# A change to a kernel

A Trainium2 kernel in raw Bass. Each change is traced through the code before it is run; then its result is given, and at the end why.

## The inputs

From the reference program:

~~~python
D_MODEL = 1024
BATCH = 1
SEQ = 128
DEPTH = 2
DEC_BATCH = 1
DEC_SEQ = 256
PAST_LEN = 128
GRID_W = 64
N_Q_HEADS = 8
N_KV_HEADS = 2
GQA_GROUP = N_Q_HEADS // N_KV_HEADS
HEAD_DIM = 64
AXIS_DIM = HEAD_DIM // 2
ATTN_WIDTH = N_Q_HEADS * HEAD_DIM
KV_WIDTH = N_KV_HEADS * HEAD_DIM
ROPE_THETA = 10000.0
Q_BLOCK = 128
HGRN_HEADS = 4
HGRN_K = 128
HGRN_V = 128
HGRN_WIDTH = HGRN_HEADS * HGRN_K
HGRN_CHUNK = 64
N_EXPERTS = 16
N_GROUPS = 4
EXPERTS_PER_GROUP = N_EXPERTS // N_GROUPS
TOP_K = 2
D_FF = 512
EPS = 1e-6
IN_WIDTHS = (ATTN_WIDTH, KV_WIDTH, KV_WIDTH, HGRN_WIDTH, HGRN_WIDTH, HGRN_WIDTH, HGRN_WIDTH, HGRN_WIDTH, D_MODEL, D_MODEL)
IN_COLS = ATTN_WIDTH + 2 * KV_WIDTH + 5 * HGRN_WIDTH + 2 * D_MODEL
kernel_name = 'hybrid_gqa_hgrn2_moe_diffusion_step'
F32 = jnp.float32
_drawn_inputs = setup_inputs
def setup_inputs(seed: int = 0) -> dict:
    key = jax.random.key(seed)
    ks = jax.random.split(key, 32)
    def nrm(k, shape, scale=1.0):
        return jax.random.normal(k, shape, F32) * scale
    return {
        'x_prompt': nrm(ks[0], (BATCH, SEQ, D_MODEL)),
        'x_sample': nrm(ks[1], (DEC_BATCH, DEC_SEQ, D_MODEL)),
        'cache_k': nrm(ks[2], (DEC_BATCH, DEPTH, N_KV_HEADS, PAST_LEN, HEAD_DIM)),
        'cache_v': nrm(ks[3], (DEC_BATCH, DEPTH, N_KV_HEADS, PAST_LEN, HEAD_DIM)),
        'state_fwd': nrm(ks[4], (DEC_BATCH, DEPTH, HGRN_HEADS, HGRN_K, HGRN_V), 0.5),
        'state_bwd': nrm(ks[5], (DEC_BATCH, DEPTH, HGRN_HEADS, HGRN_K, HGRN_V), 0.5),
        'c': nrm(ks[6], (DEC_BATCH, D_MODEL)),
        'c_ctx': nrm(ks[7], (D_MODEL,)),
        'norm1_w': 1.0 + nrm(ks[8], (DEPTH, D_MODEL), 0.02),
        'norm2_w': 1.0 + nrm(ks[9], (DEPTH, D_MODEL), 0.02),
        'w_mod': nrm(ks[10], (DEPTH, D_MODEL, 6 * D_MODEL), 0.5 * D_MODEL ** -0.5),
        'b_mod': nrm(ks[11], (DEPTH, 6 * D_MODEL), 0.02),
        'w_in': nrm(ks[12], (DEPTH, D_MODEL, IN_COLS), D_MODEL ** -0.5),
        'q_norm_w': 1.0 + nrm(ks[13], (DEPTH, HEAD_DIM), 0.02),
        'k_norm_w': 1.0 + nrm(ks[14], (DEPTH, HEAD_DIM), 0.02),
        'hgrn_lb_fwd': 1.0 + nrm(ks[15], (DEPTH, HGRN_WIDTH), 0.1),
        'hgrn_lb_bwd': 1.0 + nrm(ks[16], (DEPTH, HGRN_WIDTH), 0.1),
        'hgrn_norm_w': 1.0 + nrm(ks[17], (DEPTH, HGRN_V), 0.02),
        'w_br_attn': nrm(ks[18], (DEPTH, ATTN_WIDTH, D_MODEL), ATTN_WIDTH ** -0.5),
        'w_br_hgrn': nrm(ks[19], (DEPTH, HGRN_WIDTH, D_MODEL), HGRN_WIDTH ** -0.5),
        'w_out': nrm(ks[20], (DEPTH, D_MODEL, D_MODEL), D_MODEL ** -0.5),
        'w_router': nrm(ks[21], (D_MODEL, N_EXPERTS), D_MODEL ** -0.5),
        'b_router': nrm(ks[22], (N_EXPERTS,), 0.01),
        'w_exp_gate': nrm(ks[23], (DEPTH, N_EXPERTS, D_MODEL, D_FF), D_MODEL ** -0.5),
        'w_exp_up': nrm(ks[24], (DEPTH, N_EXPERTS, D_MODEL, D_FF), D_MODEL ** -0.5),
        'w_exp_down': nrm(ks[25], (DEPTH, N_EXPERTS, D_FF, D_MODEL), D_FF ** -0.5),
    }
def setup_inputs(seed=0):
    import zlib
    import numpy as np
    out = dict(_drawn_inputs(seed))
    spreads = {}
    factors = {'cache_k': 3.142,
     'state_fwd': 8.0,
     'state_bwd': 8.0,
     'norm1_w': 2.798,
     'q_norm_w': 8.0,
     'k_norm_w': 2.86,
     'hgrn_norm_w': 4.239}
    for name, (base, spread) in spreads.items():
        noise = np.random.default_rng([zlib.crc32(name.encode()), seed]).standard_normal(out[name].shape)
        drawn = base * np.exp(spread * noise) if base else spread * noise
        out[name] = __import__('jax').numpy.asarray(drawn.astype(out[name].dtype))
    for name, factor in factors.items():
        out[name] = (out[name] * factor).astype(out[name].dtype)
    return out
~~~

## The kernel

This version passes the check below. Parts that the changes do not touch are left out, as marked.

~~~python
from contextlib import ExitStack
import numpy as np
import concourse.bass as bass
from concourse import mybir
F32 = mybir.dt.float32
I32 = mybir.dt.int32
U8 = mybir.dt.uint8
ALU = mybir.AluOpType
ACT = mybir.ActivationFunctionType
AX = mybir.AxisListType
P = 128
D = 1024
KC = D // P
NT = 3
# ... lines 15 to 17 left out
HH, HK = 4, 128
SEG = HH * NT
# ... lines 20 to 30 left out
MODS = 12
MOD_FIRST = 4
MOD_BEHIND = {"hq": 4, "ff": 6, "fb": 8, "i": 10}
MOD_LEV = 12
MOD_LATE = 20
MIX_UNITS = [[("mod", m) for m in range(MOD_FIRST)]
             + [("q", 0), ("kv", 0)]
             + [u for kind, m in MOD_BEHIND.items() for u in ((kind, 0), ("mod", m), ("mod", m + 1))]
             + [("g", 0), ("ga", 0), ("ga", 1)] + [("mod", m) for m in range(MOD_LEV, MOD_LATE)]
             + [("wba", 0), ("gh", 0), ("gh", 1), ("wbh", 0), ("wo", 0), ("wo", 1)]
             + [("mod", m) for m in range(MOD_LATE, DEPTH * MODS)]]
MIX_UNITS += [[u for u in MIX_UNITS[0] if u[0] != "mod"]] * (DEPTH - 1)
MIX_SLOTS = 4
NU = [len(u) for u in MIX_UNITS]
UNIT_NO = [{u: n for n, u in enumerate(units)} for units in MIX_UNITS]
LAST_GROUP = {"q": NT - 1, "kv": NT - 1, "hq": HH - 1, "ff": HH - 1, "fb": HH - 1, "i": NT - 1, "g": NT - 1,
              "wba": KC - 1, "wbh": KC - 1}
def last_group(unit):
    kind, i = unit
    if kind == "mod":
        return unit
    if kind in ("ga", "gh"):
# ... lines 53 to 57 left out
COL0 = {("q", 0): 0, ("kv", 0): 512, ("hq", 0): 768, ("ff", 0): 1280, ("fb", 0): 1792, ("i", 0): 2304,
        ("g", 0): 2816, ("ga", 0): 3328, ("ga", 1): 3840, ("gh", 0): 4352, ("gh", 1): 4864}
def mod_groups(first, last):
    return [(kind, m + i) for m in range(first, last, 2) for kind in ("mod", "ms") for i in range(2)]
GROUPS = [[("mod", m) for m in range(MOD_FIRST)]
          + [("q", t) for t in range(NT)] + [("kv", t) for t in range(NT)]
          + [g for kind, m in MOD_BEHIND.items()
             for g in [(kind, i) for i in range(NT if kind == "i" else HH)] + mod_groups(m, m + 2)]
          + [("g", t) for t in range(NT)] + [("ga", j) for j in range(KC)] + mod_groups(MOD_LEV, MOD_LATE)
          + [("wba", j) for j in range(KC)]
          + [(k, j) for j in range(KC) for k in ("gh", "wbh")]
          + [("wo", n) for n in range(2 * NT)] + mod_groups(MOD_LATE, DEPTH * MODS)]
GROUPS += [[g for g in GROUPS[0] if g[0] not in ("mod", "ms")]] * (DEPTH - 1)
ALL_GROUPS = [(L, g) for L in range(DEPTH) for g in GROUPS[L]]
GROUP_NO = {lg: n for n, lg in enumerate(ALL_GROUPS)}
ATT_STEPS = 4 * NT
# ... lines 74 to 81 stand in the diff
Y0 = 16 * (MAX_EXTRA * BLK // P) // 3
V0 = 3
C_ID, C_TRI, C_ONE, C_IOTA, C_E64, C_OB, C_BEFORE, C_COS, C_SIN, C_SEL = 0, 128, 256, 384, 448, 464, 480, 496, 624, 752
NCONST = 784
def shape_constants():
# ... lines 87 to 100 left out
    ang = np.concatenate([ar, ar, ac, ac], 1)
    sign = np.tile(np.repeat([-1.0, 1.0], 16), 2).astype(np.float32)
    for t in range(2):
        c[:, C_COS + HD * t:C_COS + HD * (t + 1)] = np.cos(ang[t * P:(t + 1) * P])
# ... lines 105 to 116 stand in the diff
    mod_scr = nc.dram_tensor("mod_scr", [DEPTH, 2, 6 * D], F32, kind="Internal").ap()
    y_scr = nc.dram_tensor("y_scr", [YROWS, D], F32, kind="Internal").ap()
    with ExitStack() as ctx:
        def sb(name, shape, dt=F32):
# ... lines 121 to 129 left out
        gen = sb("gen", [P, 9240])
        const = sb("const", [P, NCONST])
        masks = sb("masks", [P, LEV_STEPS, P], U8)
# ... lines 133 to 144 left out
        dec = sb("dec", [P, 2, SEG])
# ... lines 146 to 154 left out
        S = ring[:, 4:6, :].rearrange("p a b -> p (a b)")
# ... lines 156 to 162 left out
        PT = S[:, 7168:7936].rearrange("p (u k) -> p u k", u=2)
        AT = S[:, 1536:3072].rearrange("p (s t) -> p s t", s=SEG)
        E = [S[:, 3072:4608], S[:, 4608:6144]]
        orow = E[1].rearrange("p (t c) -> p t c", t=NT)
# ... lines 167 to 172 stand in the diff
        kg = [gen[:, 1536:3072], gen[:, 3072:4608]]
        Cflat = [gen[:, 4608:6156], gen[:, 6156:7704]]
        Cs = [c.rearrange("p (s t) -> p s t", s=SEG) for c in Cflat]
        v_rows = gen[:, 7704:9240].rearrange("p (t c) -> p t c", t=NT)
        recT = qh.rearrange("p (h t) -> p h t", h=HH)
        kdT = [c[:, 0:1024].rearrange("p (b c) -> p b c", b=2) for c in Cflat]
        St_out = kg[0][:, 0:1024].rearrange("p (d h v) -> p d h v", d=2, h=HH)
        St2 = kg[1][:, 0:1024].rearrange("p (d h v) -> p d h v", d=2, h=HH)
        mergedT = hrow[:, :, :].rearrange("p t c -> p (t c)").rearrange("p (j t) -> p j t", j=KC)
        gs = E[0][:, 0:768].rearrange("p (b t) -> p b t", b=2)
        wo_tmp = W[0][:, 0:1024].rearrange("p (b c) -> p b c", b=2)
        off = [0]
        def g(n):
            off[0] += n
            assert off[0] <= 9240 - 512 * (DEPTH * MODS - MOD_LATE)
# ... lines 188 to 210 left out
        masks32 = S[:, 0:LEV_STEPS * P].bitcast(I32)
# ... lines 212 to 261 left out
        at_outv = sem("at_outv")
# ... lines 263 to 266 left out
        C_ready = sem("C_ready")
# ... lines 268 to 270 left out
        lv_D = sem("lv_D")
        lv_E = sem("lv_E")
        lv_W = sem("lv_W")
        lv_mm = sem("lv_mm")
        lv_mask = sem("lv_mask")
        fin_D = sem("fin_D")
        fin_E = sem("fin_E")
        fin_W = sem("fin_W")
        kd_T = sem("kd_T")
        kd_Tv = sem("kd_Tv")
# ... lines 281 to 364 left out
        def _(sp):
# ... lines 366 to 373 left out
            def unit(L, name):
                s = UNIT_NO[L][name] % MIX_SLOTS
                kind, i = name
                dst = ring[:, s, :].rearrange("p (k n) -> p k n", k=KC)
                if kind == "mod":
                    c0 = 512 * (i % MODS)
                    src = a["w_mod"][i // MODS].rearrange("(k p) n -> p k n", p=P)[:, :, c0:c0 + 512]
                elif kind == "wba" or kind == "wbh":
                    dst = ring[:, s, :].rearrange("p (k n) -> p k n", k=4)
                    src = a["w_br_attn" if kind == "wba" else "w_br_hgrn"][L].rearrange("(k p) n -> p k n", p=P)
                elif kind == "wo":
                    src = a["w_out"][L].rearrange("(k p) n -> p k n", p=P)[:, :, 512 * i:512 * (i + 1)]
                else:
                    width = 256 if kind == "kv" else 512
                    c0 = COL0[name]
                    dst = dst[:, :, 0:width]
                    src = a["w_in"][L].rearrange("(k p) n -> p k n", p=P)[:, :, c0:c0 + width]
                sp.dma_start(dst, src).then_inc(landed[s], 16)
            def expert(L, e, s0, part):
                if part < 2:
                    src = a[("w_exp_gate", "w_exp_up")[part]][L, e, :, :].rearrange("(k p) n -> p k n", p=P)
                    dst = ring[:, s0 + part, :].rearrange("p (k n) -> p k n", k=KC)
                else:
                    src = a["w_exp_down"][L, e, :, :].rearrange("(k p) n -> p k n", p=P)
                    dst = ring[:, s0 + part, :].rearrange("p (k n) -> p k n", k=4)
                return sp.dma_start(dst, src).then_inc(landed[s0 + part], 16)
# ... lines 400 to 446 left out
        def _(pool):
# ... lines 448 to 452 left out
            def load_norm(L, which):
                src = a[("norm1_w", "norm2_w")[which]][L:L + 1, :]
                pool.dma_start(nw[:, :], src.broadcast_to([P, D])).then_inc(nw_in, 16)
            def load_mod(L, v, dst, s):
                for cnd in range(2):
                    src = mod_scr[L, cnd:cnd + 1, v * D:(v + 1) * D]
                    pool.dma_start(modb[:, dst, cnd, :], src.broadcast_to([P, D])).then_inc(s, 16)
# ... lines 460 to 470 left out
            for n, (dst, name, w) in enumerate(((qnw, "q_norm_w", HD), (knw, "k_norm_w", HD), (hnw, "hgrn_norm_w", HK))):
                for L in range(DEPTH):
                    pool.dma_start(dst[:, L, :], a[name][L:L + 1, :].broadcast_to([P, w])).then_inc(small_in, 16)
            pool.dma_start(wr[:, :, :], a["w_router"].rearrange("(k p) e -> p k e", p=P)).then_inc(small_in, 16)
            pool.dma_start(br[:, :], a["b_router"].rearrange("(a e) -> a e", a=1).broadcast_to([P, NE])).then_inc(small_in, 16)
            pool.dma_start(masks32, a["masks"]).then_inc(small_in, 16)
            for L in range(DEPTH):
# ... lines 478 to 484 left out
                for d, n in enumerate(("state_fwd", "state_bwd")):
                    pool.dma_start(St[:, d, :, :], a[n][0, L].rearrange("h k v -> k h v")).then_inc(ctx_in, 16)
                load_norm(L, 1)
                for n in range(2 * NT):
# ... lines 489 to 498 left out
                    if t > 0:
# ... lines 500 to 509 left out
                                                      bc(sin[:, :, b, :], [P, heads, 2, 16], 1), ALU.mult)
                        link(last)
                        last = pool.tensor_tensor(x, A, B, ALU.add)
                    if not isq:
# ... lines 514 to 542 stand in the diff
                    pool.wait_ge(mod_stored[b], mods_stored(MOD_LATE if L == 0 else DEPTH * MODS))
                load_mod(L, 2, 2, gate_in)
                pool.wait_ge(group, gno(L, ("wba", KC - 1)) + 1)
                pool.wait_ge(o_mm, NT * (L + 1))
# ... lines 547 to 565 left out
        def _(act):
# ... lines 567 to 572 left out
            for i, r in enumerate(range(NE * BLK, YROWS, P)):
# ... lines 574 to 578 left out
            act.activation(lbe[:, 1:3, :], lbe[:, 1:3, :], ACT.Exp).then_inc(lb_ready, 1)
# ... lines 580 to 582 left out
            def mod_copy(m):
                ps = sync_group(0, ("mod", m))
                if 2 <= m < MOD_FIRST + 2:
                    act.wait_ge(mod_bc, min(m - 1, MOD_FIRST))
                elif MOD_FIRST + 2 <= m < MOD_LATE:
                    act.wait_ge(mod_stored[m % 2], mods_stored(m - m % 2))
                act.copy(mod_parts(m), ps).then_inc(mod_evac, 1)
            def mod_store(m):
                ps = sync_group(0, ("ms", m))
                act.copy(mod_parts(m)[0:32, :], ps[0:32, :]).then_inc(ms_evac, 1)
                act.wait_ge(ms_evac, m - MOD_FIRST + 1)
                for cnd in range(2):
                    dst = mod_scr[m // MODS, cnd:cnd + 1, 512 * (m % MODS):512 * (m % MODS + 1)]
                    act.dma_start(dst, mod_parts(m)[16 * cnd:16 * cnd + 1, :]).then_inc(mod_stored[m % 2], 16)
            def mods_behind(L, kind):
                if L == 0:
                    m = MOD_BEHIND[kind]
                    mod_copy(m)
                    mod_copy(m + 1)
                    mod_store(m)
                    mod_store(m + 1)
            def norm(L, which):
                for t in range(NT):
# ... lines 606 to 612 left out
                    elif t == 0:
# ... lines 614 to 616 left out
                if L == 0 and which == 1:
                    mod_copy(MOD_LATE)
                    mod_copy(MOD_LATE + 1)
# ... lines 620 to 623 left out
            def att(L, k):
                if k < ATT_STEPS:
                    nk = P if k % NT == 0 else 3 * P
                    c0 = 80 + 8 * (k % 2)
                    act.wait_ge(at_max, ATT_STEPS * L + k + 1)
                    if k >= 2:
                        act.wait_ge(at_PT, ATT_STEPS * L + k - 1)
                    for u in range(2):
                        act.activation(prob[:, k % 2, u, 0:nk], bank[2 + u][:, 0:nk], ACT.Exp,
                                       bias=stat[:, c0 + 2 + u:c0 + 3 + u], scale=float(HD) ** -0.5,
                                       accum_out=stat[:, c0 + 4 + u:c0 + 5 + u]).then_inc(at_exp, 1)
                if 1 <= k <= ATT_STEPS:
                    nk = P if (k - 1) % NT == 0 else 3 * P
                    act.wait_ge(at_PT, ATT_STEPS * L + k)
                    if k >= 2:
# ... lines 639 to 647 stand in the diff
                        mod_copy(m)
                norm(L, 0)
                for h in range(HH - 1):
                    sync_group(L, ("hq", h))
                    act.activation(qh[:, h * TOK:(h + 1) * TOK], bank[gno(L, ("hq", h)) % 2][:, 0:TOK],
# ... lines 653 to 662 left out
                act.activation(qh[:, (HH - 1) * TOK:HH * TOK], ps[:, 0:TOK], ACT.Sigmoid).then_inc(sig_done, 1)
# ... lines 664 to 667 left out
                for d, kind in enumerate(("ff", "fb")):
                    for h in range(HH):
                        ps = sync_group(L, (kind, h))
                        act.activation(kg[d][:, h * TOK:(h + 1) * TOK], ps[:, 0:TOK],
# ... lines 672 to 677 left out
                    else:
                        act.wait_ge(C_ready, 2 * L + 1)
                    act.activation(scratch, kg[d], ACT.Ln).then_inc(ln_done, 1)
# ... lines 681 to 684 left out
                mods_behind(L, "i")
                for t in range(NT):
                    ps = sync_group(L, ("g", t))
# ... lines 688 to 721 stand in the diff
                    act.dma_start(dst, St_out[:, d, :, :]).then_inc(st_stored, 16)
                for t in range(NT):
                    act.wait_ge(o_mm, NT * L + t + 1)
                    act.activation(E[0][:, t * 512:(t + 1) * 512], bank[O_BANK[t]], ACT.Square).then_inc(o_sq, 1)
# ... lines 726 to 735 left out
                if L == 0:
                    mod_store(MOD_LATE)
                    mod_store(MOD_LATE + 1)
                    mod_copy(MOD_LATE + 2)
                act.wait_ge(rt_T, L + 1)
                act.activation(sc, bank[3][:, 0:NT * NE], ACT.Sigmoid).then_inc(rt_sc, 1)
                if L == 0:
                    mod_copy(MOD_LATE + 3)
                    mod_store(MOD_LATE + 2)
                    mod_store(MOD_LATE + 3)
# ... lines 746 to 778 left out
        def _(dve):
# ... lines 780 to 811 left out
            link(dve.tensor_tensor(lbT[:, 1].rearrange("p d h -> p (d h)"), lbe[:, 0, :], lbe[:, 1, :], ALU.subtract))
            link(dve.tensor_scalar(omT[:, :, :, :].rearrange("p l d h -> p (l d h)"),
                                   lbT[:, :, :, :].rearrange("p l d h -> p (l d h)"), -1.0, 1.0, ALU.mult, ALU.add))
            def norm_scale(n):
                dve.wait_ge(mods_in, 16 * 4 * n)
                dve.wait_ge(nw_in, 16 * (n + 1))
                for cnd in range(2):
                    ins = dve.scalar_tensor_tensor(modb[:, 1, cnd, :], modb[:, 1, cnd, :], 1.0, nw[:, :],
                                                   ALU.add, ALU.mult)
                link(ins)
            def norm(L, which):
# ... lines 823 to 826 left out
                dve.tensor_scalar(stat[:, 0:NT], stat[:, 0:NT], 1.0 / D, EPS, ALU.mult, ALU.add).then_inc(ms_done, 1)
                dve.wait_ge(rstd_done, n + 1)
                for t in range(NT):
# ... lines 830 to 832 left out
                    dve.tensor_tensor(hrow[:, t, :], hrow[:, t, :], modb[:, 0, cnd, :], ALU.add).then_inc(h_ready, 1)
# ... lines 834 to 837 left out
            def att(L, k):
                if k < ATT_STEPS:
                    nk = P if k % NT == 0 else 3 * P
                    c0 = 80 + 8 * (k % 2)
                    dve.wait_ge(at_scores, ATT_STEPS * L + k + 1)
# ... lines 843 to 845 left out
                    dve.wait_ge(at_exp, 2 * (ATT_STEPS * L + k + 1))
# ... lines 847 to 851 left out
                if 1 <= k <= ATT_STEPS:
                    nk = P if (k - 1) % NT == 0 else 3 * P
                    dve.wait_ge(at_PT, ATT_STEPS * L + k)
                    if k >= 2:
                        dve.wait_ge(at_out, ATT_STEPS * L + k - 1)
                    dve.tensor_copy(PT[:, 0, 0:nk], bank[4][:, 0:nk]).then_inc(at_PTv, 1)
                if k >= 2:
                    r, t = (k - 2) // NT, (k - 2) % NT
                    dve.wait_ge(at_out, ATT_STEPS * L + k - 1)
# ... lines 861 to 880 stand in the diff
                        u = NT * s + t
                        dve.wait_ge(lv_mm, LEV_TILES * L + u + 1)
                        if u >= NT:
                            dve.wait_ge(lv_mask, LEV_TILES * L + u - 2)
                        A4 = AT.rearrange("p (h t) c -> p h t c", h=HH)[:, :, t, :]
                        dve.copy_predicated(A4, bc(masks[:, s, :], [P, HH, P], 1),
# ... lines 887 to 890 left out
                dve.tensor_tensor(mergedT[:, j, :], ps[:, 0:TOK], mergedT[:, j, :], ALU.mult).then_inc(wba_done, 1)
            def fin(L, i, dst, src):
                dve.wait_ge(fin_E, 4 * L + i + 1)
                dve.tensor_tensor(dst, dst, src, ALU.mult).then_inc(fin_W, 1)
            def kd_evac(L, i):
                dve.wait_ge(kd_T, 4 * L + i + 1)
                dve.tensor_copy(kdT[i // 2][:, i % 2, :], bank[2 + i]).then_inc(kd_Tv, 1)
            dve.wait_ge(nw_in, 16)
            for m in range(MOD_FIRST):
                dve.wait_ge(mod_bc, m + 1)
                cut = slice(512 * (m % 2), 512 * (m % 2 + 1))
                for cnd in range(2):
                    ps, dst = bank[2 + 2 * (m % 3) + cnd], modb[:, m // 2, cnd, cut]
                    if m < 2:
                        ins = dve.tensor_copy(dst, ps)
                    else:
                        ins = dve.scalar_tensor_tensor(dst, ps, 1.0, nw[:, cut], ALU.add, ALU.mult)
# ... lines 908 to 911 left out
            for L in range(DEPTH):
                norm(L, 0)
                if L == 0:
                    dve.wait_ge(small_in, SMALL_LOADS)
                    dve.tensor_copy(masks[:, :, :].rearrange("p s t -> p (s t)"), masks32).then_inc(masks_ready, 1)
                    dve.wait_ge(masks_ready, 1)
                for d in range(2):
                    dve.memset(Cs[d][:, :, 0:1], 0.0)
                for n in range(2 * NT):
                    isq, t = n < NT, n % NT
                    heads = NQ if isq else NKV
                    ps = sync_group(L, ("q" if isq else "kv", t))
# ... lines 924 to 932 left out
                    link(dve.tensor_reduce(ms, sq, AX.X, ALU.add))
                    dve.tensor_scalar(ms, ms, 1.0 / HD, EPS, ALU.mult, ALU.add).then_inc(qk_ms, 1)
                def hq(h):
                    ps = sync_group(L, ("hq", h))
                    dve.wait_ge(sig_done, (HH + NT) * L + h + 1)
                    x = qh[:, h * TOK:(h + 1) * TOK]
# ... lines 939 to 948 left out
                for d, kind in enumerate(("ff", "fb")):
                    for h in range(HH):
                        dve.wait_ge(f_sig, 2 * HH * L + HH * d + h + 1)
                        x = kg[d][:, h * TOK:(h + 1) * TOK]
                        dve.tensor_scalar(x, x, omT[:, L, d, h:h + 1], lbT[:, L, d, h:h + 1], ALU.mult,
                                          ALU.add).then_inc(f_done, 1)
                        att(L, ATT_AT[(kind, h)])
                    dve.wait_ge(ln_done, 2 * L + d + 1)
                    for s in range(SEG):
                        dve.tensor_tensor_scan(Cs[d][:, s, 1:129], ones, scratch[:, s * P:(s + 1) * P], 0.0,
                                               ALU.mult, ALU.add)
                    dve.tensor_scalar(kg[d], kg[d], -1.0, 1.0, ALU.mult, ALU.add).then_inc(C_ready, 1)
# ... lines 961 to 965 left out
                    dve.tensor_tensor(sg[:, t, :], ps, sg[:, t, :], ALU.mult).then_inc(sg_mul, 1)
                    if ("g", t) in ATT_AT:
                        att(L, ATT_AT[("g", t)])
# ... lines 969 to 984 stand in the diff
                    dve.tensor_copy(St_out[:, d, :, :], bank[b].rearrange("p (h v) -> p h v", h=HH)).then_inc(st_ready, 1)
                dve.wait_ge(ctx_in, 16 * 5 * (L + 1))
                for d, b, t in ((0, 3, 1), (1, 5, 2)):
                    dve.wait_ge(st_mm, 4 * L + 3 + d)
                    for h in range(HH):
                        ins = dve.scalar_tensor_tensor(St2[:, d, h, :], St[:, d, h, :], dec[:, d, h * NT + t:h * NT + t + 1],
                                                       bank[b][:, h * P:(h + 1) * P], ALU.mult, ALU.add)
                    ins.then_inc(st_ready, 1)
                wba(L, 3)
                for t in range(NT):
                    dve.wait_ge(o_sq, NT * L + t + 1)
                    ms = stat[:, 64 + 4 * t:68 + 4 * t]
                    link(dve.tensor_reduce(ms, E[0][:, t * 512:(t + 1) * 512].rearrange("p (h v) -> p h v", h=HH),
                                           AX.X, ALU.add))
                    dve.tensor_scalar(ms, ms, 1.0 / HK, EPS, ALU.mult, ALU.add).then_inc(o_ms, 1)
# ... lines 1000 to 1010 left out
                for j in range(KC):
# ... lines 1012 to 1015 left out
                    dve.tensor_tensor(mergedT[:, j, :], mergedT[:, j, :], gs[:, j % 2, :], ALU.add).then_inc(merged, 1)
                dve.wait_ge(gate_in, 16 * (4 * L + 2))
                for n in range(2 * NT):
# ... lines 1019 to 1024 left out
                    dve.tensor_tensor(x, x, wo_tmp[:, n % 2, :], ALU.add).then_inc(x_mid, 1)
                norm(L, 1)
                def one_hot(dst, where, done):
                    for t in range(NT):
                        ins = dve.tensor_scalar(dst[:, t, :], iota, where[:, t:t + 1] if len(where.shape) == 2
                                                else where[:, t, :], None, ALU.is_equal)
                    ins.then_inc(done, 1)
                def xT_view(dst):
# ... lines 1033 to 1070 left out
                dve.tensor_tensor(selm, oh0, oh1, ALU.add).then_inc(rt_sel, 1)
# ... lines 1072 to 1107 left out
                with dve.Fori(0, NE // 2) as p:
                    for j in range(2):
# ... lines 1110 to 1125 left out
                        with dve.If(more > 0):
                            with dve.Fori(0, more):
                                b = dve.snap(further)
                                dve.tensor_scalar(pv, pv, -float(BLK), None, ALU.add).then_inc(v_dve, 1)
# ... lines 1130 to 1147 left out
                for t in range(NT):
# ... lines 1149 to 1153 left out
                    dve.tensor_tensor(xs[:, t, :], xs[:, t, :], y0, ALU.add).then_inc(x_done, 1)
        @block.tensor
        def _(pe):
# ... lines 1157 to 1175 left out
            def mod(m):
                w = unit_in(0, ("mod", m))
                ps = start_group(0, ("mod", m))
                if m == 0:
                    pe.wait_ge(layer_in, 16 * DEPTH)
                for k in range(KC // 4):
                    for q in range(4):
                        pe.matmul(ps[32 * q:32 * q + 32, :], cst[:, 2 * q + k, :, :].rearrange("p c r -> p (c r)"),
                                  w[:, 2 * q + k, :], start=(k == 0), stop=(k == 1 and q > 0))
                for j in range(4):
                    r = 4 * (m % MODS) + j
                    ins = pe.matmul(ps[0:32, P * j:P * (j + 1)], ident[:, r:r + 1].broadcast_to([P, 32]),
                                    brow[:, m // MODS, :], start=False, stop=(j == 3))
                finish_group(ins)
# ... lines 1190 to 1232 left out
            def att(L, k):
                if k < ATT_STEPS:
                    r, t = k // NT, k % NT
                    k0, nk = (0, P) if t == 0 else (P, 3 * P)
                    if k >= 1:
                        pe.wait_ge(at_exp, 2 * (ATT_STEPS * L + k))
# ... lines 1239 to 1242 left out
                if 1 <= k <= ATT_STEPS:
                    nb = 1 if (k - 1) % NT == 0 else 3
                    pe.wait_ge(at_prob, ATT_STEPS * L + k)
                    if k >= 2:
                        pe.wait_ge(at_PTv, ATT_STEPS * L + k - 1)
                        pe.wait_ge(at_PTa, ATT_STEPS * L + k - 1)
# ... lines 1249 to 1252 left out
                if k >= 2:
# ... lines 1254 to 1256 left out
                    pe.wait_ge(at_PTv, ATT_STEPS * L + kk + 1)
                    pe.wait_ge(at_PTa, ATT_STEPS * L + kk + 1)
                    if kk >= 1:
                        pe.wait_ge(at_outv, ATT_STEPS * L + kk)
                    g0 = HD * (r // 2)
                    for u in range(2):
                        for i, b in enumerate(blocks):
# ... lines 1264 to 1266 left out
            def lev(L, s):
                pe.wait_ge(lv_W, LEV_STEPS * L + s + 1)
                for t in range(NT):
                    u = NT * s + t
                    if u >= 4:
# ... lines 1272 to 1284 stand in the diff
                    ins = transpose(bank[2 + i][:, P * h:P * (h + 1)], E[d][:, c:c + P])
                ins.then_inc(kd_T, 1)
            def block64(dst_gate, dst_up, x, wg, wu):
                last = []
                for dst, w in ((dst_gate, wg), (dst_up, wu)):
                    if w is None:
                        continue
                    for k in range(KC):
                        for hf in range(2):
                            ins = pe.matmul(dst[64 * hf:64 * hf + 64, 0:256], x[:, k, :], w[:, k, 256 * hf:256 * (hf + 1)],
                                            start=(k == 0), stop=(k == KC - 1))
                    last.append(ins)
                return last[-1]
            def gather64(dst, sel1):
                for t in range(NT):
                    for hf in range(2):
                        ins = pe.matmul(dst[64 * hf:64 * hf + 64, :], sel1[:, t, :], hrow[:, t, 512 * hf:512 * (hf + 1)],
                                        start=(t == 0), stop=(t == NT - 1))
                return ins
            def down64(dst, x, w):
                for k in range(4):
                    for hf in range(2):
                        ins = pe.matmul(dst[64 * hf:64 * hf + 64, :], x[:, k, :], w[:, k, 512 * hf:512 * (hf + 1)],
                                        start=(k == 0), stop=(k == 3))
                return ins
            def turn(dst, src, n):
                for c in range(n):
                    ins = transpose(dst[:, P * c:P * (c + 1)], src[:, P * c:P * (c + 1)])
# ... lines 1313 to 1320 left out
            for L in range(DEPTH):
# ... lines 1322 to 1324 left out
                else:
                    for m in range(MOD_FIRST):
                        mod(m)
# ... lines 1328 to 1334 left out
                w = unit_in(L, ("kv", 0))
                for t in range(NT):
                    rows(L, ("kv", t), w, 256, t)
# ... lines 1338 to 1367 left out
                    mods_behind(L, kind)
                pe.wait_ge(at_outv, ATT_STEPS * (L + 1))
                for j in range(KC):
# ... lines 1371 to 1397 stand in the diff
                            pe.wait_ge(kd_Tv, 4 * (L + 1))
                            for h in range(HH):
                                ins = pe.matmul(bank[b][:, P * h:P * (h + 1)], kdT[d][:, i % 2, P * h:P * (h + 1)],
# ... lines 1401 to 1406 stand in the diff
                            for h in range(HH):
                                sgm = h * NT + t
                                out = bank[O_BANK[t]][:, P * h:P * (h + 1)]
                                ins = pe.matmul(out, AT[:, sgm, :], v_rows[:, t, P * h:P * (h + 1)], start=True,
                                                stop=(t == 0))
                                if t > 0:
                                    s_f, s_b = (St, St2) if t == 1 else (St2, St)
                                    pe.matmul(out, W[1][:, sgm * P:(sgm + 1) * P], s_f[:, 0, h, :], start=False, stop=False)
                                    ins = pe.matmul(out, W[0][:, sgm * P:(sgm + 1) * P], s_b[:, 1, h, :], start=False,
# ... lines 1416 to 1439 left out
                if L == 0:
                    mod(MOD_LATE)
                    mod(MOD_LATE + 1)
# ... lines 1443 to 1446 left out
                if L == 0:
                    mod_sum(MOD_LATE)
                    mod_sum(MOD_LATE + 1)
                    mod(MOD_LATE + 2)
# ... lines 1451 to 1520 left out
def kernel(**inputs):
# ... lines 1522 to 1532 left out
    consts, masks = shape_constants()
# ... lines 1534 to 1539 left out
~~~

## The check

Each version is built for the chip and then run in the instruction-level simulator with its race detector on. The run must end, and the outputs must be finite and agree with the reference within bounds. A version can fail by a data race, a semaphore race, a deadlock, NaN or inf, wrong values, a read of memory that it has not written, or a refusal by the build. The simulator fills memory that was never written with NaN and refuses most reads of bytes that still belong to an earlier tile.

## Change 1, to the kernel above

~~~diff
--- before.py
+++ after.py
@@ -74,8 +74,7 @@
 ATT_AT = {g: k for k, g in enumerate([("hq", 3)] + [("ff", h) for h in range(HH)] + [("fb", h) for h in range(HH)]
                                      + [("i", t) for t in range(NT)] + [("g", 0), ("g", 1)])}
 NLEV = 7
-LEV_STEPS = 2 * NLEV + 1
-LEV_AT = {g: k for k, g in enumerate([("ga", j) for j in range(KC)] + [("mod", m) for m in range(MOD_LEV, MOD_LATE - 1)])}
+LEV_STEPS = NLEV + 1
 LEV_TILES = LEV_STEPS * NT
 O_BANK = (6, 7, 2)
 SMALL_LOADS = 16 * 9
@@ -105,12 +104,10 @@
         c[:, C_SIN + HD * t:C_SIN + HD * (t + 1)] = np.sin(ang[t * P:(t + 1) * P]) * sign
     masks = np.zeros((P, LEV_STEPS, P), np.int32)
     s, t = np.arange(P)[:, None], np.arange(P)[None, :]
+    masks[:, 0] = s == t
     for lev in range(NLEV):
         m = 64 >> lev
-        same = (s // (2 * m)) == (t // (2 * m))
-        masks[:, 2 * lev] = same & (s % (2 * m) < m) & (t % (2 * m) >= m)
-        masks[:, 2 * lev + 1] = same & (s % (2 * m) >= m) & (t % (2 * m) < m)
-    masks[:, 2 * NLEV] = s == t
+        masks[:, lev + 1] = ((s // (2 * m)) == (t // (2 * m))) & ((s // m) != (t // m))
     return c, masks.reshape(P, -1)
 def build(nc, a, o):
     y_prompt, y_sample, new_k, new_v, new_sf, new_sb = o
@@ -167,6 +164,7 @@
         MB = modb[:, 0:2].rearrange("p a b c -> p (a b c)")
         attnT = MB[:, 0:1536].rearrange("p (r t) -> p r t", r=4)
         W = [S[:, 6144:7680], MB[:, 1536:3072]]
+        LR = (E, W)
         St = MB[:, 3072:4096].rearrange("p (d h v) -> p d h v", d=2, h=HH)
         scratch = W[1]
         qh = gen[:, 0:1536]
@@ -514,29 +512,31 @@
                         link(last)
                         last = pool.tensor_scalar(Kd[:, t, :, 1, :], x, 1.0, None, ALU.mult)
                     last.then_inc(qk_ready, 1)
+                pool.wait_ge(at_outv, ATT_STEPS * (L + 1))
+                pool.wait_ge(C_ready, 2 * (L + 1))
+                for s in range(1, LEV_STEPS):
+                    m = 64 >> (s - 1)
+                    if s >= 2:
+                        pool.wait_ge(lv_mm, LEV_TILES * L + NT * (s - 1))
+                    base, mid = [], []
+                    for d in range(2):
+                        base.append(Cs[d][:, :, 1 - d:129 - d].rearrange("p s (b u m) -> p s b u m", u=2, m=m))
+                        mids = Cs[d][:, :, m:m + 128 - 2 * m + 1:2 * m] if m < 64 else Cs[d][:, :, 64:65]
+                        mid.append(mids.unsqueeze(3).broadcast_to([P, SEG, 64 // m, m]))
+                    left, right = (x.rearrange("p (s b u m) -> p s b u m", s=SEG, u=2, m=m) for x in LR[s % 2])
+                    pool.tensor_tensor(left[:, :, :, 0, :], mid[0], base[0][:, :, :, 0, :], ALU.subtract)
+                    pool.tensor_tensor(left[:, :, :, 1, :], base[1][:, :, :, 1, :], mid[1], ALU.subtract).then_inc(lv_D, 1)
+                    pool.tensor_tensor(right[:, :, :, 0, :], mid[1], base[1][:, :, :, 0, :], ALU.subtract)
+                    pool.tensor_tensor(right[:, :, :, 1, :], base[0][:, :, :, 1, :], mid[0], ALU.subtract).then_inc(lv_D, 1)
+                for d, dst in ((0, E[0]), (1, W[0])):
+                    pool.wait_ge(lv_mm, LEV_TILES * L + NT * (LEV_STEPS - 1 + d))
+                    end = Cs[d][:, :, 128:129].broadcast_to([P, SEG, P])
+                    pool.tensor_tensor(dst.rearrange("p (s t) -> p s t", s=SEG), end, Cs[d][:, :, 1 - d:129 - d],
+                                       ALU.subtract).then_inc(fin_D, 1)
                 for t in range(NT):
                     pool.wait_ge(sg_mul, NT * L + t + 1)
                     s4 = sg[:, t, :].rearrange("p (h v) -> p h v", h=HH)
                     pool.tensor_tensor(s4, s4, bc(hnw[:, L, :], [P, HH, HK], 1), ALU.mult).then_inc(sg_ready, 1)
-                pool.wait_ge(at_outv, ATT_STEPS * (L + 1))
-                for s in range(2 * NLEV):
-                    m, d = 64 >> (s // 2), s % 2
-                    pool.wait_ge(C_ready, 2 * L + d + 1)
-                    if s >= 2:
-                        pool.wait_ge(lv_W, LEV_STEPS * L + s - 1)
-                    base = Cs[d][:, :, 1 - d:129 - d].rearrange("p s (b u m) -> p s b u m", u=2, m=m)
-                    mid = Cs[d][:, :, m:m + 128 - 2 * m + 1:2 * m] if m < 64 else Cs[d][:, :, 64:65]
-                    mid = mid.unsqueeze(3).broadcast_to([P, SEG, 64 // m, m])
-                    out = E[d].rearrange("p (s b u m) -> p s b u m", s=SEG, u=2, m=m)
-                    pool.tensor_tensor(out[:, :, :, 0, :], mid, base[:, :, :, 0, :], ALU.subtract)
-                    pool.tensor_tensor(out[:, :, :, 1, :], base[:, :, :, 1, :], mid, ALU.subtract).then_inc(lv_D, 1)
-                pool.wait_ge(lv_W, LEV_STEPS * (L + 1))
-                for d, dst in ((0, E[0]), (1, W[0])):
-                    if d == 1:
-                        pool.wait_ge(lv_mm, LEV_TILES * (L + 1))
-                    end = Cs[d][:, :, 128:129].broadcast_to([P, SEG, P])
-                    pool.tensor_tensor(dst.rearrange("p (s t) -> p s t", s=SEG), end, Cs[d][:, :, 1 - d:129 - d],
-                                       ALU.subtract).then_inc(fin_D, 1)
                 for t in range(NT):
                     mean_root(o_ms, NT * L + t + 1, 64 + 4 * t, HH, o_rstd)
                 for b in range(2):
@@ -639,9 +639,11 @@
                         act.wait_ge(at_out, ATT_STEPS * L + k - 1)
                     act.copy(PT[:, 1, 0:nk], bank[5][:, 0:nk]).then_inc(at_PTa, 1)
             def lev(L, s):
-                if s < 2 * NLEV:
-                    act.wait_ge(lv_D, 2 * NLEV * L + s + 1)
-                    act.activation(E[s % 2], E[s % 2], ACT.Exp).then_inc(lv_E, 1)
+                if s < LEV_STEPS:
+                    for side in range(2):
+                        act.wait_ge(lv_D, 2 * (NLEV * L + s - 1) + side + 1)
+                        x = LR[s % 2][side]
+                        act.activation(x, x, ACT.Exp).then_inc(lv_E, 1)
             for L in range(DEPTH):
                 if L == 0:
                     for m in range(MOD_FIRST):
@@ -688,34 +690,27 @@
                     act.activation(sg[:, t, :], ps, ACT.Sigmoid).then_inc(sig_done, 1)
                     if ("g", t) in ATT_AT:
                         att(L, ATT_AT[("g", t)])
-                lev(L, 0)
-                lev(L, 1)
                 for j in range(KC):
                     ps = sync_group(L, ("ga", j))
                     act.activation(mergedT[:, j, :], ps[:, 0:TOK], ACT.Sigmoid).then_inc(ga_ready, 1)
-                    lev(L, LEV_AT[("ga", j)] + 2)
-                if L == 0:
-                    for m in range(MOD_LEV, MOD_LATE, 2):
-                        for i in range(2):
-                            mod_copy(m + i)
-                            if ("mod", m + i) in LEV_AT:
-                                lev(L, LEV_AT[("mod", m + i)] + 2)
-                        mod_store(m)
-                        mod_store(m + 1)
-                else:
-                    for s in range(KC + 2, LEV_STEPS):
-                        lev(L, s)
-                act.wait_ge(lv_mm, LEV_TILES * L + NT * 14)
-                act.activation(W[1].rearrange("p (s t) -> p s t", s=SEG), Cs[0][:, :, 1:129], ACT.Exp)
+                    lev(L, j + 1)
+                act.wait_ge(lv_mm, LEV_TILES * L + NT * (LEV_STEPS - 1))
+                act.activation(E[1].rearrange("p (s t) -> p s t", s=SEG), Cs[1][:, :, 0:128], ACT.Exp)
                 for d in range(2):
                     ins = act.activation(dec[:, d, :], Cs[d][:, :, 128], ACT.Exp)
                 ins.then_inc(fin_E, 1)
                 act.wait_ge(fin_D, 2 * L + 1)
                 act.activation(E[0], E[0], ACT.Exp).then_inc(fin_E, 1)
+                act.wait_ge(lv_mm, LEV_TILES * (L + 1))
+                act.activation(W[1].rearrange("p (s t) -> p s t", s=SEG), Cs[0][:, :, 1:129], ACT.Exp).then_inc(fin_E, 1)
                 act.wait_ge(fin_D, 2 * L + 2)
                 act.activation(W[0], W[0], ACT.Exp).then_inc(fin_E, 1)
-                act.wait_ge(lv_W, LEV_STEPS * (L + 1))
-                act.activation(E[1].rearrange("p (s t) -> p s t", s=SEG), Cs[1][:, :, 0:128], ACT.Exp).then_inc(fin_E, 1)
+                if L == 0:
+                    for m in range(MOD_LEV, MOD_LATE, 2):
+                        mod_copy(m)
+                        mod_copy(m + 1)
+                        mod_store(m)
+                        mod_store(m + 1)
                 act.wait_ge(st_ready, 4 * L + 2)
                 for d in range(2):
                     dst = (new_sf, new_sb)[d][0, L].rearrange("h k v -> k h v")
@@ -861,20 +856,19 @@
                     dve.tensor_copy(attnT[:, r, t * P:(t + 1) * P], bank[6][:, 0:P]).then_inc(at_outv, 1)
             def lev(L, s):
                 lev_mask(L, s - 2)
-                if s < LEV_STEPS:
-                    if s >= 2:
-                        dve.wait_ge(lv_mm, LEV_TILES * L + NT * (s - 1))
-                    if s < 2 * NLEV:
-                        m, d = 64 >> (s // 2), s % 2
-                        dve.wait_ge(lv_E, 2 * NLEV * L + s + 1)
-                        Wv, Ev, qv, kv = (x.rearrange("p (s b u m) -> p s b u m", s=SEG, u=2, m=m)
-                                          for x in (W[d], E[d], qh, kg[d]))
-                        for u in range(2):
-                            src = kv if u == d else qv
-                            ins = dve.tensor_tensor(Wv[:, :, :, u, :], src[:, :, :, u, :], Ev[:, :, :, u, :], ALU.mult)
-                    else:
-                        ins = dve.tensor_tensor(W[0], kg[0], kg[1], ALU.add)
-                    ins.then_inc(lv_W, 1)
+                if s == 0:
+                    dve.wait_ge(C_ready, 2 * (L + 1))
+                    dve.tensor_tensor(LR[0][0], kg[0], kg[1], ALU.add).then_inc(lv_W, 1)
+                elif s < LEV_STEPS:
+                    m = 64 >> (s - 1)
+                    left, right = LR[s % 2]
+                    dve.wait_ge(lv_E, 2 * (NLEV * L + s - 1) + 1)
+                    for u in range(2):
+                        x, k = (v.rearrange("p (s b u m) -> p s b u m", s=SEG, u=2, m=m)[:, :, :, u, :]
+                                for v in (left, kg[u]))
+                        dve.tensor_tensor(x, x, k, ALU.mult)
+                    dve.wait_ge(lv_E, 2 * (NLEV * L + s - 1) + 2)
+                    dve.tensor_tensor(right, right, qh, ALU.mult).then_inc(lv_W, 1)
             def lev_mask(L, s):
                 if s >= 0:
                     for t in range(NT):
@@ -969,16 +963,14 @@
                 dve.wait_ge(kv_stored, 16 * 2 * (L + 1))
                 for s in range(LEV_STEPS + 2):
                     lev(L, s)
-                fin(L, 0, W[1], qh)
+                fin(L, 0, E[1], kg[1])
                 fin(L, 1, E[0], kg[0])
                 wba(L, 0)
-                fin(L, 2, W[0], qh)
-                fin(L, 3, E[1], kg[1])
-                kd_evac(L, 0)
-                kd_evac(L, 1)
+                for i in range(4):
+                    kd_evac(L, i)
                 wba(L, 1)
-                kd_evac(L, 2)
-                kd_evac(L, 3)
+                fin(L, 2, W[1], qh)
+                fin(L, 3, W[0], qh)
                 wba(L, 2)
                 for i, (d, b) in enumerate(((0, 2), (1, 4))):
                     dve.wait_ge(st_mm, 4 * L + i + 1)
@@ -1272,13 +1264,13 @@
                         pe.wait_ge(lv_mask, LEV_TILES * L + u - 3)
                     for h in range(HH):
                         c = (h * NT + t) * P
-                        lhs = W[s % 2][:, c:c + P]
-                        rhs = lhs if s < 2 * NLEV else qh[:, c:c + P]
+                        lhs = LR[s % 2][0][:, c:c + P]
+                        rhs = (LR[s % 2][1] if s > 0 else qh)[:, c:c + P]
                         ins = pe.matmul(bank[2 + u % 4][:, P * h:P * (h + 1)], lhs, rhs, start=True, stop=True)
                     ins.then_inc(lv_mm, 1)
             def kd(L, i):
                 d, t = i // 2, ((0, 1), (0, 2))[i // 2][i % 2]
-                pe.wait_ge(fin_W, 4 * L + (2 if d == 0 else 4))
+                pe.wait_ge(fin_W, 4 * L + 2)
                 pe.wait_ge(lv_mask, LEV_TILES * (L + 1))
                 for h in range(HH):
                     c = (h * NT + t) * P
@@ -1371,27 +1363,19 @@
                     if j % 4 == 0:
                         w = unit_in(L, ("ga", j // 4))
                     cols(L, ("ga", j), w, P * (j % 4), hT, KC)
-                    lev(L, LEV_AT[("ga", j)])
+                    lev(L, j)
                 if L == 0:
                     for m in range(MOD_LEV, MOD_LATE, 2):
-                        for i in range(2):
-                            mod(m + i)
-                            if ("mod", m + i) in LEV_AT:
-                                lev(L, LEV_AT[("mod", m + i)])
+                        mod(m)
+                        mod(m + 1)
                         mod_sum(m)
                         mod_sum(m + 1)
-                else:
-                    for s in range(KC, LEV_STEPS):
-                        lev(L, s)
                 w = unit_in(L, ("wba", 0))
                 for j in range(KC):
                     cols(L, ("wba", j), w, P * j, attnT, 4)
-                    if j == 0:
-                        kd(L, 0)
-                        kd(L, 1)
                     if j == 1:
-                        kd(L, 2)
-                        kd(L, 3)
+                        for i in range(4):
+                            kd(L, i)
                     if j == 2:
                         pe.wait_ge(vrow_ready, NT * (L + 1))
                         for d, b, i, t in ((0, 2, 0, 0), (1, 4, 2, 0), (0, 3, 1, 1), (1, 5, 3, 2)):
@@ -1401,6 +1385,7 @@
                                                 v_rows[:, t, P * h:P * (h + 1)], start=True, stop=True)
                             ins.then_inc(st_mm, 1)
                     if j == 3:
+                        pe.wait_ge(fin_W, 4 * (L + 1))
                         for t in range(NT):
                             if t > 0:
                                 pe.wait_ge(st_ready, 4 * (L + 1))
~~~

### Trace

1. Hunks in order.
- Constants: `LEV_STEPS` 15→8, `LEV_TILES` 45→24, `LEV_AT` dropped.
- Masks: index 0 is the diagonal, indices 1..7 hold both triangles of a level.
- `LR = (E, W)` names left/right pairs: even steps E, odd steps W.
- Pool: level differences go straight into E/W, two `lv_D` per level; the `sg_ready` loop moves behind them; new `fin_D` waits.
- ACT: two exps per level, final exps reordered (E[1], E[0], W[1], W[0]), mod copies moved behind them.
- DVE: in-place multiplies; fins reordered; all four `kd_evac` moved before fin 2 and fin 3.
- PE: separate lhs/rhs; `kd` needs only `fin_W` 4L+2 and runs at j == 1; new `fin_W` wait at j == 3.

2. Are the masks and products still right? For m=64, left u=0 is `mid[0] - base[0]` times `kg[0]`, the forward key; left u=1 is `base[1] - mid[1]` times `kg[1]`, the backward key. Right u=0 and u=1 are the backward and forward queries, times `qh`. The new mask keeps pairs in one 2m block and different halves, which is forward plus backward. Diagonal plus seven levels covers all 128×128 entries of AT. Log decays are not positive, so no exponent is positive. Values agree with the old scheme.

3. Shapes: 1548/12 = 129 columns per segment; left and right halves are partition plus three dimensions, as in the old Pool instructions. All operands are SBUF, legal for Pool. `masks32` shrinks to 1024 words, matching the DRAM mask of 8×128.

4. Counts. `lv_D`: seven levels × 2 = 14 per layer. ACT at s=1 waits 1 and 2; at s=4, 7 and 8; at s=7, 13 and 14. `lv_E` also rises 14; DVE waits the same numbers. `lv_W`: 1 at s=0 and seven more, 8 in all. `lv_mm` ends at 24. These close by arithmetic.

5. Is a level buffer overwritten early? Pool s=2 writes E after `lv_mm` ≥ 3, the end of step 0, which read E[0]. At s=3 it waits 6, the end of step 1 in W. At s=7 it waits 18, the end of step 5. Pool s=1 writes W after `C_ready` 2(L+1), so the DVE scans have finished reading `scratch` (W[1]), and after final `at_outv`, so `PT`, partly inside W[0], is dead. DVE s=0 writes E[0] after its own last attention copy and the `kv_stored` wait. E[1], aliased by `orow`, is first touched by Pool at s=2, behind step 0's matmuls and thus behind that wait.

6. Same-engine reads: the diagonal add reads `kg` after `dve.wait_ge(C_ready, 2 * (L + 1))`, so the producer is waited on. The left multiplies carry no increment, but they precede the right multiply on DVE, and the Trainium skill's VectorE page calls for waits on reads of fresh results; PE waits on `lv_W` from the later instruction of a strict FIFO engine.

7. PSUM: tile u uses bank 2+u%4. PE waits `lv_mask` ≥ u-3, so tile u-4 is read. u=4 waits 1, u=23 waits 20. `kd` uses banks 2..5 after `lv_mask` 24(L+1). Closed.

8. Deadlock in the level loop? PE step 7 needs `lv_W` 8; DVE needs `lv_E` 14; ACT issues it at j=6; Pool needs `lv_mm` 18, done at j=5. Layer 0 then runs the mods: ACT reaches `mod_copy(12)` only after four final exps, which need `lv_mm` 24 and `fin_D` 2. PE has finished step 7 before the mods, so the chain ends. The delayed `sg_ready` needs only `sg_mul`, given by DVE before its levels.

9. Final exps. E's last use is step 6, covered by `lv_mm` 21; W's is step 7, covered by 24. `fin_E` 1 covers E[1] and `dec`, 2 covers E[0], 3 W[1], 4 W[0]; the four fins match. PE reads W only after `pe.wait_ge(fin_W, 4 * (L + 1))`.

10. What else do the moved `kd_evac` calls touch? `kdT = [c[:, 0:1024]... for c in Cflat]`, so they overwrite the Cs buffers. `kd_evac(L, 0)` writes `Cflat[0][:, 0:512]`; i=2 and i=3 write `Cflat[1][:, 0:1024]`. Remaining readers of Cs: ACT reads `Cs[0][:, :, 1:129]` for W[1], signalled by `fin_E` 3; Pool reads `Cs[1]` for W[0], signalled by `fin_D` 2, which ACT passes on as `fin_E` 4.

11. What orders those reads before the writes? Formerly fin 3 (`fin_E` 4) stood before the first `kd_evac`, with ACT's W[1] exp placed before `fin_E` 1. Now DVE has waited only for `fin_E` 4L+2. `kd_T` comes from PE behind `fin_W` 4L+2 and `lv_mask` 24(L+1), both DVE increments. None carries ACT's third exp or Pool's second subtraction.

12. Could the groups in between order them? In layer 0, the mod groups stand before wba, and ACT evacuates them after all final exps. `start_group` is not printed; if it waits for the previous user of its bank, wba 0 is behind ACT's mod evacuations and layer 0 is ordered. In layer 1, `GROUPS` has no mods: wba 0 and wba 1 follow ga 6 and ga 7, whose `ga_ready` increments precede the final exps. A bank-reuse wait there gives nothing. The four omitted lines before wba's multiply are not visible; the operands printed there are a group bank and `mergedT`, neither tied to the final exps.

13. Layer 1 by hand: `fin_E` reaches 6; DVE runs fin 0 and 1, `fin_W` reaches 6; PE transposes and DVE copies bank 2 into `Cflat[0]`. ACT may be in its W[1] exp and Pool in its roughly double-length two-input subtraction over `Cs[1]`. Even if the timing is favourable, no semaphore orders them.

14. Weighing: the level arithmetic, counts, banks and progress all close. The expected fault is a write-after-read race on `Cflat[0]` against ACT, and on `Cflat[1]` against Pool, at layer 1 at the latest. Wrong values would only follow from it, so the race detector should report first.

Verdict before the run: it fails with a data race (chance of passing: 7 in 100).

### Result

The version failed with a data race.

~~~text
RaceCondition: Single-core race (core 0)
WRITE(gen) without proper synchronization with prior op READ(gen) which is Activation instruction #372, but this WRITE is only synchronized with Activation instructions through #371.
Prior Instruction I-1571 : ACT Activation wait:S[lv_mm]>=48 out=[dt.float32@modb_set+1536:[[6144, 128], [1, 1536]]] in=[dt.float32@gen_set+4609:[[9240, 128], [129, 12], [1, 128]], 0, 1, 0] func=ActivationFunctionType.Exp  update:S[fin_E]++1
Current Instruction I-3223 : DVE TensorCopy wait:S[kd_T]>=5 out=[dt.float32@gen_set+4608:[[9240, 128], [1, 512]]] in=[dt.float32@pS_set:[[1024, 128], [1, 512]]]  update:S[kd_Tv]++1
~~~

## Trying a fix

Steps 11 to 13 found this fault. I-1571 is ACT's `W[1]` exp, layer 1's third `fin_E` increment; I-3223 is layer 1's `kd_evac(L, 0)`. Writes to `kdT[0]` need `fin_E` 4L+3. Writes to `kdT[1]` need 4L+4, which also carries Pool's second `fin_D`.

~~~diff
--- before.py
+++ after.py
@@ -889,4 +889,5 @@
             def kd_evac(L, i):
                 dve.wait_ge(kd_T, 4 * L + i + 1)
+                dve.wait_ge(fin_E, 4 * L + 3 + i // 2)
                 dve.tensor_copy(kdT[i // 2][:, i % 2, :], bank[2 + i]).then_inc(kd_Tv, 1)
             dve.wait_ge(nw_in, 16)
~~~

Counts 4L+3 and 4L+4 put the last readers of each `Cs` buffer before its `kdT` writes. ACT and Pool reach them after `lv_mm` 24(L+1), with no need of `kd_Tv` or `st_mm`, so the wait adds no cycle. `fin 2` and `fin 3` keep their new place. Layer 0 had already run clean to this point, so the chief risk is a second fault in the unprinted rest of layer 1. Chance of passing: 89 in 100.

The patched version passed the check.

The pass confirms that the two counts close the race and that the added wait neither deadlocks nor uncovers another fault; the patched version was not run on a chip. The patch cures the fault. "Writes to `kdT[1]` need 4L+4" is too strong: `fin_D` 2L+2 already ends Pool's read of `Cs[1]`, so the patch also makes copies 2 and 3 wait for the `W[0]` exp, which does not touch `Cs[1]`. Fins 2 and 3 ahead of the copies would also order them.

## Why change 1 failed

The deciding rule, from the Trainium skill's overview page, is that engines run in parallel and are ordered only by semaphores. Before the change, fin 2 and fin 3 stood ahead of the first `kd_evac` on DVE, and ACT's `W[1]` exp preceded the first `fin_E` increment of the layer. A chip could read overwritten decays and give wrong values (not run).

The trace in hindsight. The verdict before the run was right. Steps 10 to 13 decided it, and they hold. The result settles that the ACT read of `Cflat[0]` races in layer 1. The message names no layer 0 pair, which fits step 12's view that the mod groups may order layer 0; that view rested on the unprinted `start_group`, and the same step left the lines before wba's multiply open. The second pair, Pool's read of `Cs[1]` against copies 2 and 3, is likely real, but no run named it; the patched version closes it with `fin_E` 4L+4.

To carry over. When a reorder moves a write into an aliased buffer, a read of its old contents, or a wait or an increment between them, list every remaining reader of the old contents on each engine. Check that the writer's waits reach, directly or through other engines, an increment on each read itself or, for a compute read, on a later compute instruction or drain of its engine, in the layer without filler groups too.
